# A change to a kernel

A Trainium2 kernel in raw Bass. Each change is traced through the code before it is run; then its result is given, and at the end why.

## The inputs

From the reference program:

~~~python
D_MODEL = 1024
BATCH = 1
SEQ = 256
DEPTH = 1
GRID_W = 64
CTX_LEN = 256
N_MOD = 6
EPS = 1e-6
F_GROUPS = 8
F_GROUP_DIM = 128
F_WIDTH = F_GROUPS * F_GROUP_DIM
D_INNER = 2 * D_MODEL
HEAD_DIM = 64
N_HEADS = D_INNER // HEAD_DIM
N_GROUPS = 4
HEADS_PER_GROUP = N_HEADS // N_GROUPS
D_STATE = 128
BC_WIDTH = N_GROUPS * D_STATE
CONV_K = 5
CHUNK = 128
N_EXPERTS = 32
TOP_K = 4
D_FF = D_MODEL
SWIGLU_LIMIT = 7.0
SWIGLU_ALPHA = 1.702
MOE_BLOCK = 128
OFF_X = 0
OFF_BF = OFF_X + D_INNER
OFF_BB = OFF_BF + BC_WIDTH
OFF_DT = OFF_BB + BC_WIDTH
OFF_CF = OFF_DT + 2 * N_HEADS
OFF_CB = OFF_CF + BC_WIDTH
OFF_Z = OFF_CB + BC_WIDTH
OFF_F = OFF_Z + D_INNER
OFF_GF = OFF_F + F_WIDTH
OFF_GS = OFF_GF + D_MODEL
IN_COLS = OFF_GS + D_MODEL
XB_CH = OFF_DT
CONV_CH = XB_CH + 2 * BC_WIDTH
DEPTH_2 = 2
GROUP = D_MODEL // N_GROUPS
CHUNK_2 = 64
HGRN_HEADS = 4
GLA_HEADS = 4
GLA_KEY = GROUP // (2 * GLA_HEADS)
GLA_GATE_RANK = 16
GLA_GATE_NORM = 16.0
RWKV_HEADS = 4
RWKV_DECAY_RANK = 64
def setup_inputs(seed=0):
    out = dict(first_inputs(seed))
    for name, value in second_inputs(seed + 1).items():
        if name != "x":
            out[name + "_2"] = value
    return out
def setup_inputs(seed=0):
    import zlib
    import numpy as np
    out = dict(_drawn_inputs(seed))
    spreads = {}
    factors = {'ctx': 2.69,
     'c_ctx': 2.869,
     'conv_b': 4.05,
     'ssd_norm_w': 2.67,
     'b_router': 3.187,
     'b_gate_up': 8.0,
     'b_down': 6.454,
     'ln1_g_2': 2.701,
     'ln2_g_2': 3.417,
     'ln2_b_2': 3.505,
     'hgrn_lb_logits_2': 5.695,
     'hgrn_norm_g_2': 22.452,
     'gla_gate_b_2': 7.056,
     'gla_norm_g_2': 23.291,
     'rwkv_w2_2': 7.322,
     'rwkv_a0_2': 6.337,
     'rwkv_k_k_2': 26.453,
     'rwkv_k_a_2': 7.441,
     'rwkv_r_k_2': 5.085,
     'rwkv_lnx_g_2': 22.822,
     'rwkv_lnx_b_2': 31.46,
     'rwkv_v0_2': 8.0,
     'rwkv_v1_2': 3.509,
     'rwkv_v2_2': 3.426}
    for name, (base, spread) in spreads.items():
        noise = np.random.default_rng([zlib.crc32(name.encode()), seed]).standard_normal(out[name].shape)
        drawn = base * np.exp(spread * noise) if base else spread * noise
        out[name] = jnp.asarray(drawn.astype(out[name].dtype))
    for name, factor in factors.items():
        out[name] = (out[name] * factor).astype(out[name].dtype)
    return out
~~~

## The kernel

This version passes the check below. Parts that the changes do not touch are left out, as marked.

~~~python
import concourse.bass as bass
from concourse import mybir
from contextlib import ExitStack
import numpy as np
F32 = mybir.dt.float32
ALU = mybir.AluOpType
ACT = mybir.ActivationFunctionType
D = 1024
KT = D // 128
N = 256
NHEAD = 32
D_IN = 2048
XB = 3072
OFF_DT, OFF_CF, OFF_Z, OFF_F, OFF_GF, OFF_GS = 3072, 3136, 4160, 6208, 7232, 8256
NEXP, TOPK = 32, 4
FFE = 1408 // 128
# ... lines 17 to 32 left out
FRONT = ([("gs", m) for m in range(8)] + [("u", i) for i in range(4)] + [("z", 0), ("z", 1)]
# ... lines 34 to 86 left out
        at, where, cols = 0, {}, []
# ... lines 88 to 100 left out
    def add(at, ap, lo=0):
# ... lines 102 to 121 left out
        self.base, self.i, self.s = base, i, s
    def expert(self, n=0):
        return self.s + n if self.i is None else self.i * 2 + (self.s + n)
# ... lines 125 to 127 left out
    def at(self, per, n):
        return per * (self.base + self.s) + n if self.i is None else self.i * (2 * per) + (per * (self.base + self.s) + n)
class Count:
    def __init__(self):
        self.n, self.i, self.per, self.at = 0, None, 0, 0
    def enter(self, i, per):
        self.i, self.per, self.at = i, per, self.n
# ... lines 135 to 140 left out
def build(nc, a, out, where1, where2):
    ctx = ExitStack()
    with ctx:
# ... lines 144 to 146 left out
        def S(name):
            if name not in sems:
                sems[name] = ctx.enter_context(nc.semaphore(name))
            return sems[name]
        P = [ctx.enter_context(nc.psum_tensor(f"P{i}", [128, 512], F32)) for i in range(8)]
# ... lines 152 to 156 left out
        small = sb("small", [128, 1024])
        cs32 = sb("cs32", [128, KT, 32])
        R = sb("R", [128, 33280])
# ... lines 160 to 164 left out
        def reg(at, *dims):
            v = R[:, at:at + int(np.prod(dims))]
            if len(dims) == 2:
                v = v.rearrange("p (a b) -> p a b", a=dims[0])
            if len(dims) == 3:
                v = v.rearrange("p (a b c) -> p a b c", a=dims[0], b=dims[1])
            return v
        hT = reg(0, KT, 2 * N)
        XT = reg(4096, 4, D_IN)
# ... lines 174 to 226 left out
        most = small[:, 342:343]
# ... lines 228 to 238 left out
        CAP0 = 96
# ... lines 240 to 246 left out
        gl64 = reg(26624, 512)
        ul64 = reg(27136, 512)
        sg64 = reg(27648, 512)
        gl32 = reg(28160, 512)
        ul32 = reg(28672, 512)
        sg32 = reg(29184, 512)
        ys64 = reg(29696, 512)
        ys32 = reg(30208, 512)
# ... lines 255 to 260 left out
        iota1 = reg(30720, 1024)
        diag = reg(26624, 8, 128)
        top0 = small[:, 0:16]
        sloti = small[:, 16:24].bitcast(I32)
        wk = small[:, 24:32]
        cnt0 = small[:, 96:128]
        start0 = small[:, 128:160]
        offs = small[:, 160:256].bitcast(I32)
        tmp0 = small[:, 256:320].rearrange("p (c e) -> p c e", c=2)
# ... lines 270 to 277 left out
        sc64 = reg(0, 384)
        uc64 = reg(384, 384)
        c64 = reg(768, 384)
        c32 = reg(1152, 384)
        sc32 = reg(1536, 384)
# ... lines 283 to 288 stand in the diff
        def k2(n):
            at, w = where2[n]
# ... lines 291 to 399 left out
        START, at = {}, 0
# ... lines 401 to 421 left out
        def dense_halves(e):
            off = 128 * FFE
# ... lines 424 to 434 left out
        ACTS = ["lb_sig", "tanh_ready", "wa_sig", "cum_exp", "prev_exp", "vm_sig", "sin_ready", "hsig", "f_log", "hg_sig"]
        def scalar(name, l):
            first = [x for x in ACTS if x not in ("lb_sig", "vm_sig")]
# ... lines 438 to 451 left out
        flags = st[:, 8:10].bitcast(mybir.dt.int32)
# ... lines 453 to 471 left out
        def landed(eng, i, topk):
            for j in range(2 * topk):
                if j == 2 * topk - 1 or back_group(j, topk) != back_group(j + 1, topk):
                    eng.wait_ge(S(f"back{back_group(j, topk)}"), back_value(i, j, topk))
# ... lines 476 to 482 left out
        def visits8(eng, p):
            for s in range(2 if p else 8):
                yield Visit(8 * p, None, s)
            if p:
                with eng.Fori(0, 2) as i:
                    for s in range(2, 4):
                        yield Visit(8 * p, i, s)
                for s in range(6, 8):
# ... lines 491 to 496 stand in the diff
            return x.at(15, 3 + j - (3 if final(x) and j >= 14 else 0))
        def m_act(x, j):
            return x.at(11, 3 + j - (3 if final(x) and j >= 11 else 0))
        def later(x):
            return 2 if x.i is not None else NEXP - 1 - x.s
        def wait(eng, name, value):
            if not isinstance(value, int) or value > 0:
                eng.wait_ge(S(name), value)
        @block.sync
        def _(sp):
            cu = Count()
            def load(unit):
                slot = cu.n % 3
                if cu.n >= 3:
                    sp.wait_ge(S("unit_used"), cu.value(cu.n - 2))
                for h, (src, k, w) in enumerate(unit):
                    dst = WS[:, 2 * slot + h, 0:k * w].rearrange("p (k c) -> p k c", k=k)
                    sp.dma_start(dst, src).then_inc(S(f"w_loaded{slot}"), 16)
                cu.n += 1
            def m_load(x, j, u, e):
                slot, value = x.unit(j)
                for h, (src, k, w) in enumerate(m_units(e)[u]):
                    sp.dma_start(half(slot, h)[:, 0:k * w].rearrange("p (k c) -> p k c", k=k), src)\
                        .then_inc(S(f"m_load{slot}"), 16)
            def m_sweep(p):
                v0 = Visit(8 * p, None, 0)
                wait(sp, "m_pe", 88 * p)
                if p == 0:
                    sp.wait_ge(S("unit_used"), max(n for n in range(cu.n) if n % 3 == 0) + 1)
                m_load(v0, -2, 0, 0)
# ... lines 527 to 534 stand in the diff
                        sp.wait_ge(S("m_pe"), x.at(11, -9 + 4))
                    m_load(x, 0, 2, e)
                    if first and p == 0:
                        sp.wait_ge(S("mm_free"), START["out1"] + 4)
                    if not first:
                        sp.wait_ge(S("m_pe"), x.at(11, -9 + 8))
                    m_load(x, 1, 3, e)
                    m_load(x, 2, 4, e)
                    if not first:
# ... lines 544 to 553 stand in the diff
                        sp.wait_ge(S("m_pe"), m_pe(x, 4))
                        m_load(x, 8, 8, e)
                    else:
                        sp.wait_ge(S("m_pe"), x.at(11, -9 + 10))
                        m_load(x, 4, 6, e)
                        sp.wait_ge(S("m_pe"), x.at(11, -9 + 11))
                        m_load(x, 5, 7, e)
                        sp.wait_ge(S("m_pe"), m_pe(x, 2))
# ... lines 562 to 569 left out
            def a_sweep(p):
                v0 = Visit(NEXP * p, None, 0)
                wait(sp, "a_pool", v0.at(18, 0))
# ... lines 573 to 635 left out
        def _(pe):
            cu, tick, ffc = Count(), Count(), Count()
            ident = k1("ident")
            def mm(out, lhsT, rhs, start=True, stop=True):
                return nc.tensor.matmul(out, lhsT, rhs, start=start, stop=stop, skip_group_check=True)
            def turn(out, in_):
                return nc.tensor.transpose(out, in_, ident[0:in_.shape[0], 0:in_.shape[0]])
# ... lines 643 to 928 left out
            def router(i, ne, src):
# ... lines 930 to 941 left out
                wtok, lg, msk, keep = routing(ne)
# ... lines 943 to 947 left out
            def place(b, q, p, rows):
# ... lines 949 to 958 left out
            def m_sweep(p):
                def wcol(slot, k, w):
                    return half(slot, k // 4)[:, w * (k % 4):w * (k % 4) + w]
                def loaded(x, j):
# ... lines 963 to 973 stand in the diff
                            k = r + 4 * (q // 2)
                            last = mm(bank[32 * q:32 * q + 32, 0:w], xg[:, k, 64:96], wcol(slots[q % 2], k, w), r == 0, r == 3)
                    last.then_inc(S("m_pe"), 1)
                v0 = Visit(8 * p, None, 0)
                slots = [loaded(v0, -2), loaded(v0, -1)]
                pe.wait_ge(S("m_xg"), v0.at(1, 1))
                wide(P[0], XG2[:, 0], slots, 512)
                narrow(P[1], XG2[:, 0], slots, 512)
                for x in visits8(pe, p):
                    xg, xn = XG2[:, x.s % 2], XG2[:, (x.s + 1) % 2]
                    first = x.i is None and x.s == 0
# ... lines 985 to 999 stand in the diff
                        pe.wait_ge(S("m_dve"), x.at(15, 3 - 15 + 11) if not first else x.at(15, 1))
                        wide(P[0], xn, g, 512)
                    if not first:
                        pe.wait_ge(S("m_dve"), x.at(15, 3 - 15 + 14))
                        pe.wait_ge(S("m_act"), x.at(11, 3 - 11 + 7))
                    pe.wait_ge(S("m_dve"), m_dve(x, 8))
# ... lines 1006 to 1019 stand in the diff
                            pe.wait_ge(S("m_dve"), x.at(15, 2))
                        narrow(P[1], xn, g, 512)
                    for d in range(3):
                        slot = loaded(x, 6 + d - (2 if final(x) else 0))
                        if d == 0:
                            pe.wait_ge(S("m_act"), m_act(x, 7))
                            pe.wait_ge(S("m_dve"), m_dve(x, 10))
                            if not first:
                                pe.wait_ge(S("m_dve"), x.at(15, 3 - 15 + 15))
                        def wrow(kk, n):
                            return half(slot, kk // 2)[:, D * (kk % 2) + 512 * n:D * (kk % 2) + 512 * n + 512]
                        nk = min(4, FFE - 4 * d)
# ... lines 1032 to 1039 stand in the diff
                                    c0 = 512 + 64 * kk + 32 * d if d < 2 else 960 + 32 * kk
                                    last = mm(P[7][32 * q:32 * q + 32, :], aT[:, c0:c0 + 32], wrow(kk, q % 2),
                                              d + r == 0, d == 2 and kk + 2 >= nk)
                        last.then_inc(S("m_pe"), 1)
                pe.wait_ge(S("m_dve"), 120 * (p + 1))
                pe.wait_ge(S("m_act"), 88 * (p + 1))
            def a_sweep(p):
                def wcol(slot, k):
                    return half(slot, k // 4)[:, 512 * (k % 4):512 * (k % 4) + 512]
                def wrow(k, n):
                    return half(4 + k // 4, k % 4 // 2)[:, D * (k % 2) + 512 * n:D * (k % 2) + 512 * n + 512]
                def wide(bank, xg, s0):
                    for k in range(KT):
                        for t in range(2):
                            last = mm(bank[64 * t:64 * t + 64, :], xg[:, k, 0:64], wcol(s0 + t, k), k == 0, k == KT - 1)
                    return last
                def narrow(bank, xg, s0):
                    for r in range(4):
                        for q in range(4):
                            k = r + 4 * (q // 2)
                            last = mm(bank[32 * q:32 * q + 32, :], xg[:, k, 64:96], wcol(s0 + q % 2, k), r == 0, r == 3)
                    return last
# ... lines 1062 to 1076 left out
                for x in visits(pe, p):
                    xg = XG2[:, x.s % 2]
# ... lines 1079 to 1100 left out
                    for k in range(KT):
                        for t in range(2):
                            c0 = 128 * (k % 4) + 64 * (k // 4)
# ... lines 1104 to 1107 left out
                    for r in range(4):
                        for q in range(4):
                            k = r + 4 * (q // 2)
                            c0 = 64 * (k % 4) + 32 * (k // 4)
# ... lines 1112 to 1125 left out
            def dense(rhs):
                nf = FFE
                for e in range(2):
                    first = ffc.n
                    for u in range((nf + 1) // 2):
                        n = unit()
                        w = 128 * min(2, nf - 2 * u)
                        for j in range(2 * u, min(2 * u + 2, nf)):
                            if ffc.n >= 4:
                                pe.wait_ge(S("ff_free"), first + j - 3 if j >= 4 else first)
                            for h in range(2):
                                for k in range(KT):
                                    c0 = k * w + 128 * (j % 2)
# ... lines 1139 to 1436 left out
            def mark(ins, name):
                c = counts.setdefault(name, Count())
                c.n += 1
                ins.then_inc(S(name), 1)
                eng.wait_ge(S(name), c.value(c.n))
# ... lines 1442 to 1446 left out
        def _(dve):
# ... lines 1448 to 1450 left out
            def V(ins):
                mark(ins, "dve")
# ... lines 1453 to 1459 left out
            def tt(out, a_, b_, op=ALU.mult):
                return v.tensor_tensor(out=out, in0=a_, in1=b_, op=op)
            def ts(out, in_, s1, s2, op0=ALU.mult, op1=ALU.add):
                return v.tensor_scalar(out, in_, s1, s2, op0, op1)
            def stt(out, in0, s, in1, op0=ALU.mult, op1=ALU.mult):
                return v.scalar_tensor_tensor(out=out, in0=in0, scalar=s, in1=in1, op0=op0, op1=op1)
# ... lines 1466 to 1638 left out
            def router(i, ne, topk):
                wtok, lg, msk, keep = routing(ne)
                gt, eq, pre = (rt[:, k, 0:2 * ne].rearrange("p (c e) -> p c e", c=2) for k in range(3))
                def wide(x):
                    return x.to_broadcast([128, 2, ne])
# ... lines 1644 to 1663 left out
            def weights(i, ne):
                wtok, lg, msk, keep = routing(ne)
                gt, e_ = (rt[:, k, 0:2 * ne].rearrange("p (c e) -> p c e", c=2) for k in (0, 3))
                dve.wait_ge(S("lg_exp"), 2 * i + 2)
                V(tt(gt, msk, e_))
# ... lines 1669 to 1674 stand in the diff
                sel, val = tmp0[:, 0, 0:ne], tmp0[:, 1, 0:ne]
                for p in range(1, 3):
                    V(ts(sel, cnt, float(CAP0 * p), None, ALU.is_gt, ALU.bypass))
                    V(ts(val, cnt, -float(CAP0), float(CAP0 * p), ALU.add, ALU.min))
                    V(stt(val, val, -float(N * topk), start, ALU.add, ALU.add))
                    V(tt(val, val, sel))
                    V(ts(offs[:, 32 * p:32 * p + ne], val, float(N * topk), None, ALU.add, ALU.bypass))
                V(v.reduce_max(most, cnt, mybir.AxisListType.X))
                mark(ts(flags[:, i:i + 1], most, float(CAP0), None, ALU.is_gt, ALU.bypass), "cnt_ready")
            def slots(i, ne, topk):
                wtok, lg, msk, keep = routing(ne)
                key = pair(32, ne)
                n, b = ready(f"rkn{i}")
                cnt, start = cnt0[:, 0:ne], start0[:, 0:ne]
                V(v.tensor_copy(cnt, b[:, 64:64 + ne]))
# ... lines 1690 to 1695 stand in the diff
                for c in range(2):
                    V(v.max(out=top0[:, 8 * c:8 * c + 8], in_=key[:, c, :]))
                dve.wait_ge(S("pool_set"), 2 + 2 * i)
                for q in range(topk):
                    cols = slice(256 * q, 256 * q + 256)
                    for c in range(2):
                        V(ts(Gs[:, c, cols], iota1[:, cols], top0[:, 8 * c:8 * c + 1], None, ALU.is_equal, ALU.bypass))
                        for k in range(1, topk):
                            ins = stt(Gs[:, c, cols], iota1[:, cols], top0[:, 8 * c + k:8 * c + k + 1], Gs[:, c, cols],
                                      ALU.is_equal, ALU.add)
                            if c and k == topk - 1:
                                mark(ins, "G_half")
# ... lines 1708 to 1718 stand in the diff
                mark(v.memset(st[:, 14:15], 0.0), "slots_ready")
            def a_sweep(p):
                def step(ins, name, value):
                    ins.then_inc(S(name), 1)
                    dve.wait_ge(S(name), value)
                def gate64(x, n):
# ... lines 1725 to 1727 left out
                    ts(gl64, gl64, 7.0, None, ALU.min, ALU.bypass).then_inc(S("a_gl64"), 1)
                def gate32(x, n):
# ... lines 1730 to 1733 left out
                    ts(g, g, 7.0, None, ALU.min, ALU.bypass).then_inc(S("a_gl32"), 1)
# ... lines 1735 to 1741 left out
                for x in visits(dve, p):
# ... lines 1743 to 1766 left out
                    v.tensor_copy(ys64, P[6][:, :]).then_inc(S("a_y64f"), 1)
                    dve.wait_ge(S("a_shy"), x.at(1, 1))
                    tt(ys32[0:64, :], P[7][0:64, :], ys32[0:64, :], ALU.add).then_inc(S("a_y32f"), 1)
            def combine(i, topk, rows, c, k):
                j = c * topk + k
                if j == 0 or back_group(j, topk) != back_group(j - 1, topk):
# ... lines 1773 to 1780 stand in the diff
                lo32 = slice(0, 64)
                v0 = Visit(8 * p, None, 0)
                dve.wait_ge(S("m_act"), v0.at(11, 1))
                op(tt(gl64, P[0][:, :], sg64), 1)
                dve.wait_ge(S("m_act"), v0.at(11, 2))
                op(tt(gl32[lo32, :], P[1][lo32, :], gl32[lo32, :], ALU.add), 2)
                own(v0.at(15, 2))
# ... lines 1788 to 1820 stand in the diff
                        dve.wait_ge(S("m_act"), m_act(x, 10))
# ... lines 1822 to 1830 stand in the diff
                    for j in range(FFE):
                        b = P[j % 4]
# ... lines 1833 to 1843 left out
            for c in range(2):
                dve.wait_ge(S(f"back{back_group(c * TOPK, TOPK)}"), back_value(0, c * TOPK, TOPK))
                first = back[:, c * TOPK, :]
# ... lines 1847 to 2143 left out
        def _(act_):
            mark, note = marker(act_)
            roots = [0]
            def fn(out, in_, f, **kw):
                return nc.scalar.activation(out, in_, f, **kw)
# ... lines 2149 to 2305 left out
            def a_sweep(p):
# ... lines 2307 to 2313 left out
                def gate_sig(x, n):
                    act_.wait_ge(S("a_gl32"), x.at(1, n + 1))
                    fn(sg32[0:64, :], gl32[0:64, :], ACT.Sigmoid, scale=1.702).then_inc(S("a_sg32"), 1)
# ... lines 2317 to 2324 left out
                for x in visits(act_, p):
                    act_.wait_ge(S("a_u32"), x.at(1, 1))
                    fn(ul32[0:64, :], P[3][64:128, :], ACT.Copy).then_inc(S("a_shu"), 1)
                    act_.wait_ge(S("a_t32"), x.at(1, 1))
                    fn(aT32, P[5][:, 0:256], ACT.Copy).then_inc(S("a_t32c"), 1)
# ... lines 2330 to 2332 left out
                        gate_sig(x, 1)
                    act_.wait_ge(S("a_yfree"), x.at(1, 1))
# ... lines 2335 to 2342 stand in the diff
                op(fn(sg64, P[0][:, :], ACT.Sigmoid))
                act_.wait_ge(S("m_pe"), v0.at(11, 2))
                op(fn(gl32[lo, :], P[1][hi, :], ACT.Copy))
# ... lines 2346 to 2373 stand in the diff
                    act_.wait_ge(S("ff_free"), n + 1)
                    mark(fn(sg[:, j % 2, :], gl[:, j % 2, :], ACT.Sigmoid), "sg_ready")
# ... lines 2376 to 2384 left out
            def project(l, upto):
                while held[0] < 32 * l + upto:
# ... lines 2387 to 2389 left out
                    fn(PT[0:w, ORDER2[j], :], P[j % 2][0:w, 0:N], ACT.Copy).then_inc(S("p_free"), 1)
                    held[0] += 1
                    act_.wait_ge(S("p_free"), held[0])
# ... lines 2393 to 2398 stand in the diff
                    mark(fn(lbc[:, 0:2], lbc[:, 0:2], ACT.Sigmoid), "scalar_step")
                act_.wait_ge(S("vector_step"), mixed("rw_shift", l))
# ... lines 2401 to 2408 left out
                project(l, tiles("kk"))
# ... lines 2410 to 2514 left out
        def _(pool):
# ... lines 2516 to 2519 left out
            def tt(out, a_, b_, op=ALU.mult):
                return g_.tensor_tensor(out=out, in0=a_, in1=b_, op=op)
# ... lines 2522 to 2550 left out
            for i, (d, step, c, g) in enumerate(SSD):
                hs = slice(32 * d + 8 * g, 32 * d + 8 * g + 8)
                xg = XT[:, c, 512 * g:512 * g + 512].rearrange("p (h e) -> p h e", h=8)
# ... lines 2554 to 2577 left out
            def a_sweep(p):
                def offset(e):
                    return pool.value_load(offs[0:1, bass.ds(e + 32 * p, 1)], min_val=0, max_val=NEXP * 32)
                def turn(value):
                    wait(pool, "a_pool", value)
                    pool.sem_inc(S("a_pool"), 1)
                def spread(x, w, c0):
                    big, low = bias64[w], bias32[w]
# ... lines 2586 to 2588 left out
                def columns(x, n, before):
                    off = offset(x.expert(n))
# ... lines 2591 to 2609 left out
                for x in visits(pool, p):
# ... lines 2611 to 2620 left out
                    off = offset(x.expert(0))
# ... lines 2622 to 2631 left out
            def m_sweep(p):
                def offset(e):
                    return pool.value_load(offs[0:1, bass.ds(e + 32 * p, 1)], min_val=0, max_val=2 * N)
                def columns(x, n):
                    off = offset(x.expert(n))
                    g_.tensor_copy(XG2[:, (x.s + n) % 2], XSm[:, :, bass.ds(off, CAP0)]).then_inc(S("m_xg"), 1)
                    pool.wait_ge(S("m_xg"), x.at(1, n + 1))
                if p == 0:
                    pool.wait_ge(S("cnt_ready"), 2)
                    pool.wait_ge(S("mm_free"), START["xm"] + 4)
                v0 = Visit(8 * p, None, 0)
                wait(pool, "m_pe", 88 * p)
                columns(v0, 0)
                if p == 0:
                    pool.wait_ge(S("mm_free"), START["xm"] + 8)
                columns(v0, 1)
                for x in visits8(pool, p):
# ... lines 2649 to 2669 stand in the diff
                for n in range(2 * FFE):
                    j = n % FFE
                    pool.wait_ge(S("ff_free"), n + 1)
# ... lines 2673 to 2680 left out
            pool.dma_start(posi, a["positions_2"].to_broadcast([128, N])).then_inc(S("consts2"), 16)
            small_weights(0)
            for l in range(2):
# ... lines 2684 to 2725 left out
                else:
                    pool.dma_start(wr[:, :, 0:8], a["moe_router_2"][0].rearrange("(k p) e -> p k e", p=128))\
                        .then_inc(S("router"), 16)
                    pool.dma_start(grow, a["ln2_g_2"][1:2, :].to_broadcast([128, D])).then_inc(S("router"), 16)
                if l:
                    mark(g_.iota(iota1[:, 0:512], [[1, 512]], base=1, channel_multiplier=0, allow_small_or_imprecise_dtypes=True),
                         "pool_set")
# ... lines 2733 to 2741 stand in the diff
    from concourse.bass_utils import run_bass_kernel_spmd
    nc = bacc.Bacc("TRN2", target_bir_lowering=False, num_devices=1)
    (c1, where1), (c2, where2) = constants()
# ... lines 2745 to 2755 left out
~~~

## The check

Each version is built for the chip and then run in the instruction-level simulator with its race detector on. The run must end, and the outputs must be finite and agree with the reference within bounds. A version can fail by a data race, a semaphore race, a deadlock, NaN or inf, wrong values, a read of memory that it has not written, or a refusal by the build. The simulator fills memory that was never written with NaN and refuses most reads of bytes that still belong to an earlier tile.

## Change 1, to the kernel above

~~~diff
--- before.py
+++ after.py
@@ -283,6 +283,15 @@
         uc32 = reg(31744, 384)
         aT = reg(32128, 1056)
         rows0 = nc.dram_tensor("expert_rows", (ROWS, D), F32, kind="Internal").ap()
+        SPAN = 288
+        CAP64 = 64
+        BIG = 5
+        rows1 = nc.dram_tensor("expert_rows_m", (8 * SPAN, D), F32, kind="Internal").ap()
+        key2 = small[:, 48:64].rearrange("p (c e) -> p c e", c=2)
+        top2 = small[:, 64:80]
+        code = small[:, 80:88]
+        blank = reg(2048, D)
+        ranked = small[:, 88:96]
         PT = reg(2048, 32, N)
         mixT = reg(10240, KT, N)
         C2 = reg(12288, a["const2"].shape[1])
@@ -491,6 +500,12 @@
                     yield Visit(8 * p, None, s)
         def final(x):
             return x.i is None and x.s == 7
+        def little(x, n=0):
+            return x.base == 0 and x.i is None and x.s + n >= BIG
+        def m_out(x):
+            if x.base:
+                return x.at(64, 64) - 32 * (8 - BIG)
+            return 64 * (x.s + 1) - 32 * max(0, x.s + 1 - BIG)
         def m_pe(x, j):
             return x.at(11, 2 + j - (final(x) and (1 if 6 <= j <= 7 else 2 if j >= 9 else 0)))
         def m_dve(x, j):
@@ -527,8 +542,14 @@
                 if p == 0:
                     sp.wait_ge(S("unit_used"), max(n for n in range(cu.n) if n % 3 == 1) + 1)
                 m_load(v0, -1, 1, 0)
+                def ordered(r):
+                    return sp.value_load(offs[0:1, bass.ds(r + 8, 1)], min_val=0, max_val=7)
                 for x in visits8(sp, p):
-                    e, first = x.expert(), x.i is None and x.s == 0
+                    first = x.i is None and x.s == 0
+                    if first and p == 0:
+                        e = 0
+                    else:
+                        e = ordered(x.expert())
                     if first and p == 0:
                         sp.wait_ge(S("unit_used"), max(n for n in range(cu.n) if n % 3 == 2) + 1)
                     if not first:
@@ -544,10 +565,13 @@
                         sp.wait_ge(S("m_pe"), x.at(11, -9 + 9))
                     m_load(x, 3, 5, e)
                     if not final(x):
+                        if first and p == 0:
+                            sp.wait_ge(S("cnt_ready"), 2)
+                        nxt = ordered(x.expert(1))
                         sp.wait_ge(S("m_pe"), x.at(11, -9 + 10 if not first else 2))
-                        m_load(x, 4, 0, x.expert(1))
+                        m_load(x, 4, 0, nxt)
                         sp.wait_ge(S("m_pe"), x.at(11, -9 + 11))
-                        m_load(x, 5, 1, x.expert(1))
+                        m_load(x, 5, 1, nxt)
                         sp.wait_ge(S("m_pe"), m_pe(x, 2))
                         m_load(x, 6, 6, e)
                         m_load(x, 7, 7, e)
@@ -963,11 +987,11 @@
                     slot, value = x.unit(j)
                     pe.wait_ge(S(f"m_load{slot}"), value)
                     return slot
-                def wide(bank, xg, slots, w):
+                def wide(bank, xg, slots, w, steps=1):
                     for k in range(KT):
                         for t in range(2):
                             last = mm(bank[64 * t:64 * t + 64, 0:w], xg[:, k, 0:64], wcol(slots[t], k, w), k == 0, k == KT - 1)
-                    last.then_inc(S("m_pe"), 1)
+                    last.then_inc(S("m_pe"), steps)
                 def narrow(bank, xg, slots, w):
                     for r in range(4):
                         for q in range(4):
@@ -985,15 +1009,18 @@
                     b = [loaded(x, 0), loaded(x, 1)]
                     if not first:
                         pe.wait_ge(S("m_dve"), x.at(15, 3 - 15 + 5))
-                    wide(P[2], xg, b, 512)
-                    if not first:
-                        pe.wait_ge(S("m_dve"), x.at(15, 3 - 15 + 6))
-                    narrow(P[3], xg, b, 512)
+                    low = not little(x)
+                    wide(P[2], xg, b, 512, 1 if low else 2)
+                    if low:
+                        if not first:
+                            pe.wait_ge(S("m_dve"), x.at(15, 3 - 15 + 6))
+                        narrow(P[3], xg, b, 512)
                     c = [loaded(x, 2), loaded(x, 3)]
                     pe.wait_ge(S("m_dve"), m_dve(x, 1))
-                    wide(P[2], xg, c, 384)
-                    pe.wait_ge(S("m_dve"), m_dve(x, 2))
-                    narrow(P[3], xg, c, 384)
+                    wide(P[2], xg, c, 384, 1 if low else 2)
+                    if low:
+                        pe.wait_ge(S("m_dve"), m_dve(x, 2))
+                        narrow(P[3], xg, c, 384)
                     if not final(x):
                         g = [loaded(x, 4), loaded(x, 5)]
                         pe.wait_ge(S("m_xg"), x.at(1, 2))
@@ -1006,14 +1033,16 @@
                     for j in range(4):
                         last = turn(P[4][:, 128 * j:128 * j + 128], ul64[:, 128 * j:128 * j + 128])
                     last.then_inc(S("m_pe"), 1)
-                    for j in range(4):
-                        turn(P[5][:, 64 * j:64 * j + 64], ul32[0:64, 128 * j:128 * j + 128])
+                    if low:
+                        for j in range(4):
+                            turn(P[5][:, 64 * j:64 * j + 64], ul32[0:64, 128 * j:128 * j + 128])
                     for j in range(3):
-                        turn(P[5][:, 256 + 64 * j:320 + 64 * j], c64[0:64, 128 * j:128 * j + 128])
-                    for j in range(3):
-                        last = turn(P[6][:, 32 * j:32 * j + 32], c32[0:32, 128 * j:128 * j + 128])
-                    last.then_inc(S("m_pe"), 1)
-                    if not final(x):
+                        last = turn(P[5][:, 256 + 64 * j:320 + 64 * j], c64[0:64, 128 * j:128 * j + 128])
+                    if low:
+                        for j in range(3):
+                            last = turn(P[6][:, 32 * j:32 * j + 32], c32[0:32, 128 * j:128 * j + 128])
+                    last.then_inc(S("m_pe"), 2 if little(x, 1) and not final(x) else 1)
+                    if not final(x) and not little(x, 1):
                         if not first:
                             pe.wait_ge(S("m_dve"), x.at(15, 3 - 15 + 12))
                         else:
@@ -1032,8 +1061,9 @@
                         for kk in range(nk):
                             c0 = 128 * kk + 64 * d if d < 2 else 768 + 64 * kk
                             for t in range(2):
-                                mm(P[6][64 * t:64 * t + 64, :], aT[:, c0:c0 + 64], wrow(kk, t), d + kk == 0, d == 2 and kk == nk - 1)
-                        for r in range(2):
+                                last = mm(P[6][64 * t:64 * t + 64, :], aT[:, c0:c0 + 64], wrow(kk, t),
+                                          d + kk == 0, d == 2 and kk == nk - 1)
+                        for r in range(2 if low else 0):
                             for q in range(4):
                                 kk = r + 2 * (q // 2)
                                 if kk < nk:
@@ -1669,6 +1699,32 @@
                 V(v.reduce_sum(den, gt, mybir.AxisListType.X))
                 V(v.reciprocal(den, den))
                 V(tt(wtok, gt, den.unsqueeze(2).to_broadcast([128, 2, ne])))
+            def ordered():
+                whole = 12582912.0
+                cnt, start = cnt0[:, 0:8], start0[:, 0:8]
+                e_, n_, at, top = (tmp0[:, k // 2, 8 * (k % 2):8 * (k % 2) + 8] for k in range(4))
+                V(ts(e_, iota1[:, 0:8], 1024.0, -1024.0))
+                V(tt(code, start, e_, ALU.add))
+                V(stt(code, cnt, 8192.0, code, ALU.mult, ALU.add))
+                V(v.memset(code[:, 0:1], 512.0 * 8192))
+                V(v.max(out=ranked, in_=code))
+                V(ts(n_, ranked, -4095.5, 1.0 / 8192, ALU.add, ALU.mult))
+                V(ts(n_, n_, whole, -whole, ALU.add, ALU.add))
+                V(stt(at, n_, -8192.0, ranked, ALU.mult, ALU.add))
+                V(ts(e_, at, -511.5, 1.0 / 1024, ALU.add, ALU.mult))
+                V(ts(e_, e_, whole, -whole, ALU.add, ALU.add))
+                V(stt(at, e_, -1024.0, at, ALU.mult, ALU.add))
+                V(v.tensor_copy(offs[:, 8:16], e_))
+                V(ts(e_, e_, float(SPAN), None, ALU.mult, ALU.bypass))
+                for p in range(3):
+                    for ranks, size in ((slice(0, BIG), CAP0), (slice(BIG, 8), CAP64)):
+                        base = float(size + CAP0 * (p - 1) if p else 0)
+                        V(ts(offs[:, 32 * p:32 * p + 8][:, ranks], at[:, ranks], base, float(2 * N), ALU.add, ALU.min))
+                        V(ts(offs[:, 32 * p + 16:32 * p + 24][:, ranks], e_[:, ranks], base, None, ALU.add, ALU.bypass))
+                V(v.reduce_max(most, cnt, mybir.AxisListType.X))
+                V(ts(top[:, 0:1], most, float(CAP0), None, ALU.is_gt, ALU.bypass))
+                V(ts(top[:, 1:2], n_[:, BIG:BIG + 1], float(CAP64), None, ALU.is_gt, ALU.bypass))
+                mark(tt(flags[:, 1:2], top[:, 0:1], top[:, 1:2], ALU.max), "cnt_ready")
             def spans(i, ne, topk):
                 cnt, start = cnt0[:, 0:ne], start0[:, 0:ne]
                 V(v.tensor_copy(offs[:, 0:ne], start))
@@ -1690,6 +1746,11 @@
                 V(tt(cnt, cnt, b[:, 64 + ne:64 + 2 * ne], ALU.add))
                 V(v.tensor_tensor_scan(start, k1("ones")[:, 0:ne], cnt, 0.0, ALU.mult, ALU.add))
                 V(tt(start, start, cnt, ALU.subtract))
+                if i:
+                    dve.wait_ge(S("pool_set"), 4)
+                    V(ts(code, iota1[:, 0:8], float(SPAN), -float(SPAN)))
+                    V(tt(key2, b[:, 0:2 * ne].rearrange("p (c e) -> p c e", c=2),
+                         code.unsqueeze(1).to_broadcast([128, 2, ne]), ALU.add))
                 F(n, tt(key, b[:, 0:2 * ne].rearrange("p (c e) -> p c e", c=2),
                         start.unsqueeze(1).to_broadcast([128, 2, ne]), ALU.add))
                 V(tt(key, key, msk))
@@ -1708,11 +1769,19 @@
                             else:
                                 V(ins)
                     if q == 1:
-                        spans(i, ne, topk)
+                        if i:
+                            ordered()
+                        else:
+                            spans(i, ne, topk)
                 weights(i, ne)
                 sel = tmp0[:, 0, 0:ne]
+                if i:
+                    V(tt(key2, key2, msk))
+                    for c in range(2):
+                        V(v.max(out=top2[:, 8 * c:8 * c + 8], in_=key2[:, c, :]))
+                place = top2 if i else top0
                 for c in range(2):
-                    V(ts(sloti[:, topk * c:topk * c + topk], top0[:, 8 * c:8 * c + topk], -1.0, None, ALU.add, ALU.bypass))
+                    V(ts(sloti[:, topk * c:topk * c + topk], place[:, 8 * c:8 * c + topk], -1.0, None, ALU.add, ALU.bypass))
                     for k in range(topk):
                         V(stt(sel, key[:, c, :], top0[:, 8 * c + k:8 * c + k + 1], wtok[:, c, :], ALU.is_equal, ALU.mult))
                         V(v.reduce_sum(wk[:, topk * c + k:topk * c + k + 1], sel, mybir.AxisListType.X))
@@ -1773,8 +1842,8 @@
                     dve.wait_ge(S(f"back{back_group(j, topk)}"), back_value(i, j, topk))
                 return stt(rows[:, c * topk, :], rows[:, j, :], wk[:, j:j + 1], rows[:, c * topk, :], ALU.mult, ALU.add)
             def m_sweep(p):
-                def op(ins, value):
-                    ins.then_inc(S("m_dve"), 1)
+                def op(ins, value, to=None):
+                    ins.then_inc(S("m_dve"), (to or value) - value + 1)
                     return value
                 def own(value):
                     dve.wait_ge(S("m_dve"), value)
@@ -1788,33 +1857,38 @@
                 dve.wait_ge(S("m_act"), v0.at(11, 3))
                 op(tt(gl32[lo32, :], gl32[lo32, :], sg32[lo32, :]), 3)
                 for x in visits8(dve, p):
+                    low = not little(x)
                     own(x.at(15, 3))
                     dve.wait_ge(S("m_pe"), m_pe(x, 1))
-                    op(tt(ul64, P[2][:, :], gl64), 1)
-                    dve.wait_ge(S("m_act"), m_act(x, 1))
-                    op(tt(ul32[lo32, :], P[3][lo32, :], ul32[lo32, :], ALU.add), 2)
-                    own(m_dve(x, 2))
-                    op(tt(ul32[lo32, :], ul32[lo32, :], gl32[lo32, :]), 3)
+                    op(tt(ul64, P[2][:, :], gl64), 1, 1 if low else 3)
+                    if low:
+                        dve.wait_ge(S("m_act"), m_act(x, 1))
+                        op(tt(ul32[lo32, :], P[3][lo32, :], ul32[lo32, :], ALU.add), 2)
+                        own(m_dve(x, 2))
+                        op(tt(ul32[lo32, :], ul32[lo32, :], gl32[lo32, :]), 3)
                     dve.wait_ge(S("m_act"), m_act(x, 2))
                     op(tt(c64[lo32, :], P[2][lo32, 0:384], sc64[lo32, :]), 4)
                     own(m_dve(x, 4))
                     dve.wait_ge(S("m_act"), m_act(x, 3))
-                    op(tt(c64[lo32, :], c64[lo32, :], uc64[lo32, :]), 5)
-                    dve.wait_ge(S("m_act"), m_act(x, 4))
-                    op(tt(c32[lo32, :], P[3][lo32, 0:384], c32[lo32, :], ALU.add), 6)
-                    own(m_dve(x, 6))
-                    dve.wait_ge(S("m_act"), m_act(x, 5))
-                    op(tt(c32[0:32, :], c32[0:32, :], sc32[0:32, :]), 7)
-                    own(m_dve(x, 7))
-                    dve.wait_ge(S("m_act"), m_act(x, 6))
-                    op(tt(c32[0:32, :], c32[0:32, :], uc32[0:32, :]), 8)
+                    op(tt(c64[lo32, :], c64[lo32, :], uc64[lo32, :]), 5, 5 if low else 8)
+                    if low:
+                        dve.wait_ge(S("m_act"), m_act(x, 4))
+                        op(tt(c32[lo32, :], P[3][lo32, 0:384], c32[lo32, :], ALU.add), 6)
+                        own(m_dve(x, 6))
+                        dve.wait_ge(S("m_act"), m_act(x, 5))
+                        op(tt(c32[0:32, :], c32[0:32, :], sc32[0:32, :]), 7)
+                        own(m_dve(x, 7))
+                        dve.wait_ge(S("m_act"), m_act(x, 6))
+                        op(tt(c32[0:32, :], c32[0:32, :], uc32[0:32, :]), 8)
                     dve.wait_ge(S("m_pe"), m_pe(x, 6))
-                    op(v.tensor_copy(aT[:, 0:512], P[4][:, :]), 9)
-                    dve.wait_ge(S("m_pe"), m_pe(x, 7))
-                    op(v.tensor_copy(aT[:, 960:1056], P[6][:, 0:96]), 10)
+                    op(v.tensor_copy(aT[:, 0:512], P[4][:, :]), 9, 9 if low else 10)
+                    if low:
+                        dve.wait_ge(S("m_pe"), m_pe(x, 7))
+                        op(v.tensor_copy(aT[:, 960:1056], P[6][:, 0:96]), 10)
                     if not final(x):
                         dve.wait_ge(S("m_act"), m_act(x, 8))
-                        op(tt(gl64, P[0][:, :], sg64), 11)
+                        op(tt(gl64, P[0][:, :], sg64), 11, 13 if little(x, 1) else 11)
+                    if not final(x) and not little(x, 1):
                         dve.wait_ge(S("m_act"), m_act(x, 9))
                         op(tt(gl32[lo32, :], P[1][lo32, :], gl32[lo32, :], ALU.add), 12)
                         own(m_dve(x, 12))
@@ -1822,9 +1896,10 @@
                         op(tt(gl32[lo32, :], gl32[lo32, :], sg32[lo32, :]), 13)
                     wait(dve, "m_yfree", x.at(1, 0))
                     dve.wait_ge(S("m_pe"), m_pe(x, 11))
-                    op(v.tensor_copy(ys64, P[6][:, :]), 14)
-                    dve.wait_ge(S("m_act"), m_act(x, 11))
-                    op(tt(ys32[lo32, :], P[7][lo32, :], ys32[lo32, :], ALU.add), 15)
+                    op(v.tensor_copy(ys64, P[6][:, :]), 14, 14 if low else 15)
+                    if low:
+                        dve.wait_ge(S("m_act"), m_act(x, 11))
+                        op(tt(ys32[lo32, :], P[7][lo32, :], ys32[lo32, :], ALU.add), 15)
             ffc = Count()
             def dense():
                 for e in range(2):
@@ -2335,8 +2410,8 @@
                     act_.wait_ge(S("a_d32"), x.at(1, 1))
                     fn(ys32[0:64, :], P[7][64:128, :], ACT.Copy).then_inc(S("a_shy"), 1)
             def m_sweep(p):
-                def op(ins):
-                    ins.then_inc(S("m_act"), 1)
+                def op(ins, steps=1):
+                    ins.then_inc(S("m_act"), steps)
                 hi, lo = slice(64, 128), slice(0, 64)
                 v0 = Visit(8 * p, None, 0)
                 act_.wait_ge(S("m_pe"), v0.at(11, 1))
@@ -2346,28 +2421,34 @@
                 act_.wait_ge(S("m_dve"), v0.at(15, 2))
                 op(fn(sg32[lo, :], gl32[lo, :], ACT.Sigmoid))
                 for x in visits8(act_, p):
-                    act_.wait_ge(S("m_pe"), m_pe(x, 2))
-                    op(fn(ul32[lo, :], P[3][hi, :], ACT.Copy))
+                    low = not little(x)
+                    if low:
+                        act_.wait_ge(S("m_pe"), m_pe(x, 2))
+                        op(fn(ul32[lo, :], P[3][hi, :], ACT.Copy))
                     act_.wait_ge(S("m_pe"), m_pe(x, 3))
-                    op(fn(sc64[lo, :], P[2][lo, 0:384], ACT.Sigmoid))
-                    op(fn(uc64[lo, :], P[2][hi, 0:384], ACT.Copy))
-                    act_.wait_ge(S("m_pe"), m_pe(x, 4))
-                    op(fn(c32[lo, :], P[3][hi, 0:384], ACT.Copy))
-                    act_.wait_ge(S("m_dve"), m_dve(x, 6))
-                    op(fn(sc32[0:32, :], c32[0:32, :], ACT.Sigmoid))
-                    op(fn(uc32[0:32, :], c32[32:64, :], ACT.Copy))
+                    op(fn(sc64[lo, :], P[2][lo, 0:384], ACT.Sigmoid), 1 if low else 2)
+                    op(fn(uc64[lo, :], P[2][hi, 0:384], ACT.Copy), 1 if low else 4)
+                    if low:
+                        act_.wait_ge(S("m_pe"), m_pe(x, 4))
+                        op(fn(c32[lo, :], P[3][hi, 0:384], ACT.Copy))
+                        act_.wait_ge(S("m_dve"), m_dve(x, 6))
+                        op(fn(sc32[0:32, :], c32[0:32, :], ACT.Sigmoid))
+                        op(fn(uc32[0:32, :], c32[32:64, :], ACT.Copy))
                     act_.wait_ge(S("m_pe"), m_pe(x, 7))
-                    op(fn(aT[:, 512:960], P[5][:, 0:448], ACT.Copy))
+                    used = slice(0 if low else 256, 448)
+                    op(fn(aT[:, 512:960][:, used], P[5][:, used], ACT.Copy), 2 if final(x) and not low else 1)
                     if not final(x):
                         act_.wait_ge(S("m_pe"), m_pe(x, 5))
-                        op(fn(sg64, P[0][:, :], ACT.Sigmoid))
+                        op(fn(sg64, P[0][:, :], ACT.Sigmoid), (3 if low else 4) if little(x, 1) else 1)
+                    if not final(x) and not little(x, 1):
                         act_.wait_ge(S("m_pe"), m_pe(x, 8))
                         op(fn(gl32[lo, :], P[1][hi, :], ACT.Copy))
                         act_.wait_ge(S("m_dve"), m_dve(x, 12))
                         op(fn(sg32[lo, :], gl32[lo, :], ACT.Sigmoid))
-                    wait(act_, "m_yfree", x.at(1, 0))
-                    act_.wait_ge(S("m_pe"), m_pe(x, 11))
-                    op(fn(ys32[lo, :], P[7][hi, :], ACT.Copy))
+                    if low:
+                        wait(act_, "m_yfree", x.at(1, 0))
+                        act_.wait_ge(S("m_pe"), m_pe(x, 11))
+                        op(fn(ys32[lo, :], P[7][hi, :], ACT.Copy))
             def dense():
                 for n in range(2 * FFE):
                     j = n % FFE
@@ -2393,6 +2474,8 @@
             def tiles(name):
                 return FILL[name][1] // KT
             for l in range(2):
+                if l:
+                    act_.wait_ge(S("blanked"), 16)
                 project(l, 5)
                 if l:
                     act_.wait_ge(S("lb_diff"), 1)
@@ -2649,21 +2732,23 @@
                     if x.i is not None or x.s < 6:
                         pool.wait_ge(S("m_pe"), m_pe(x, 4))
                         columns(x, 2)
-                    off = offset(x.expert(0))
+                    off = pool.value_load(offs[0:1, bass.ds(x.expert(0) + 32 * p + 16, 1)], min_val=0, max_val=8 * SPAN - CAP0)
                     pool.wait_ge(S("m_dve"), m_dve(x, 14))
                     for h in range(2):
-                        pool.dma_start(rows0[bass.ds(off, 64), 512 * h:512 * h + 512], ys64[64 * h:64 * h + 64, :])\
+                        pool.dma_start(rows1[bass.ds(off, 64), 512 * h:512 * h + 512], ys64[64 * h:64 * h + 64, :])\
                             .then_inc(S("m_yout"), 16)
-                    pool.wait_ge(S("m_dve"), m_dve(x, 15))
-                    for h in range(2):
-                        pool.dma_start(rows0[bass.ds(off + 64, 32), 512 * h:512 * h + 512], ys32[32 * h:32 * h + 32, :])\
-                            .then_inc(S("m_yout"), 16)
-                    pool.wait_ge(S("m_yout"), x.at(64, 64))
+                    if not little(x):
+                        pool.wait_ge(S("m_dve"), m_dve(x, 15))
+                        for h in range(2):
+                            pool.dma_start(rows1[bass.ds(off + 64, 32), 512 * h:512 * h + 512], ys32[32 * h:32 * h + 32, :])\
+                                .then_inc(S("m_yout"), 16)
+                    pool.wait_ge(S("m_yout"), m_out(x))
                     pool.sem_inc(S("m_yfree"), 1)
             def bring_back(i, topk, rows, anew=False):
+                src = rows1 if i else rows0[0:N * topk, :]
                 pool.wait_ge(S("slots_ready"), i + 1)
                 for j in range(2 * topk):
-                    g_.indirect_dma_start(rows[:, j, :], None, rows0[0:N * topk, :],
+                    g_.indirect_dma_start(rows[:, j, :], None, src,
                                           bass.IndirectOffsetOnAxis(ap=sloti[:, j:j + 1], axis=0))\
                         .then_inc(S(f"redone{i}" if anew else f"back{back_group(j, topk)}"), 16)
             def dense():
@@ -2733,9 +2818,13 @@
                     pool.wait_ge(S("mm_free"), START["ht1"] + 4)
                     pool.dma_start(brow2, a["ln2_b_2"][1:2, :].to_broadcast([128, D])).then_inc(S("router"), 16)
                     mark(g_.memset(XSm[:, :, 2 * N:MROWS], 0.0), "pool_set")
+                    pool.wait_ge(S("blanked"), 16)
                     sweeps(pool, m_sweep, 1, lambda: bring_back(1, 2, backm), lambda: landed(pool, 1, 2),
                            lambda: bring_back(1, 2, backm, True))
                 else:
+                    mark(g_.memset(blank, 0.0), "pool")
+                    pool.dma_start(rows1.rearrange("(q p) d -> p q d", p=128),
+                                   blank.unsqueeze(1).to_broadcast([128, 8 * SPAN // 128, D])).then_inc(S("blanked"), 16)
                     dense()
 def kernel(**inputs):
     import concourse.bacc as bacc
~~~

### Trace

1. Hunks in order.
- Buffers: `SPAN`, `CAP64`, `BIG`, DRAM `rows1` (2304 x 1024), `key2` small 48:64, `top2` 64:80, `code` 80:88, `ranked` 88:96, `blank` R 2048:3072.
- `little`, `m_out`: visits 5..7 of sweep 0, and the new `m_yout` target.
- sync: expert from `offs[8:16]`, plus a `cnt_ready` wait.
- PE: `low`, steps on `m_pe`; banks 1, 3, 5, 6, 7.
- DVE: `ordered()`, `key2`/`top2`, `op(..., to)` on `m_dve`.
- ACT: steps on `m_act`, and a `blanked` wait.
- Pool: row offsets, skipped 32-row stores, `bring_back` source, the blanking DMA.

2. Does the packing in `ordered()` hold? The code is cnt*8192 + 1024*e + start. Each token picks an expert once, so cnt is at most 256. The low part is at most 7168+512 = 7680, below 8192. `code[:, 0:1]` becomes 4194304, still exact in fp32, so rank 0 is always expert 0 with start 0. That agrees with the sync engine's `m_load(v0, -2, 0, 0)` and `e = 0`. All codes differ through e.

3. Unpacking: (r-4095.5)/8192 lies between -0.49994 and 0.438, so adding and subtracting 12582912 gives n. Then (start-511.5)/1024 lies between -0.4995 and 0.0005, which gives e even at start 512. The scratch `e_` 256:264, `n_` 264:272, `at` 288:296 and `top` 296:304 are disjoint. Every step is a `V` or, at the end, a `mark`, which waits for itself, so there is no stale same-engine read.

4. Are all rows covered? Big ranks have bases 0, 96, 192 with 96 rows. Little ranks have 0, 64, 160, with 64 rows and then 96, ending at 256. The largest row offset is 7*288+192 = 2208 = 8*288-96, within `max_val`. The source offset is clipped to 512, and columns from 2N are zeroed up to `MROWS`. Overrun rows stay in the expert's own span. The flag takes the true maximum above 96 or rank 5 above 64. Ranks 1..7 descend, so rank 5 bounds ranks 6 and 7. Expert 0 is tested through `cnt`, which `code` does not alter.

5. Do slots and weights still pair? Both `key` and `key2` grow with the expert, since b is at most cnt and at most 288. The descending top two therefore name the same experts in the same order. `key2` reads PSUM `b` once, before `F(n, ...)` frees it; the other input is SBUF, which is legal. `code` is reused only after `key2` consumed it.

6. Could `wait_ge(S("pool_set"), 4)`, now ahead of `F`, deadlock? Pool waits for `mm_free >= START["ht1"] + 4` between two of its `pool_set` marks. If the fourth mark came after that wait and "ht1" came after "rkn1", this would hang. The START table is left out. The names suggest that ht1 is the transposed input which the router needs before ranking. That leaves only a small doubt.

7. `m_pe` by hand. Visit 5 in sweep 0: +2 (1,2), +2 (3,4), +1 (5), +1 (6), +2 (7,8), then three, total 11. Visit 4 is full, but `little(x, 1)` merges 7 and 8 into +2. Visit 7 is final: 2+2+1+1+3 = 9, and `m_pe(x, 7)` = base+6 as counted. The grand total is 2+77+9 = 88, which matches the 88*p waits.

8. `m_dve`: visit 5 adds 3+1+4+2+3+2 = 15. Visit 7 adds 3+1+4+2+2 = 12. 3+105+12 = 120, as PE waits. Visit 4 merges 11..13 and keeps 14 and 15. `own(m_dve(x, 4))` meets exactly the fourth step.

9. `m_act`: visit 4 has seven singles, +3, then ys32, giving 11. Visit 5 has 2+4+1+4 = 11. Visit 7 has 2+4+2 = 8. The sum 3+77+8 is 88. DVE's wait for step 2 is met by sc64, and for step 3 only by uc64, because the count stands at 2 after sc64. Each counter's merged steps come from one engine; the Trainium skill gives strict FIFO for ScalarE and VectorE queues ("TensorE: Matmul & The Clock Gate").

10. Bank reuse in little visits. `wide(P[2])` waits for the previous step 5, which itself waited for ACT's uc64. The second `wide` waits for step 1. P5 256:448 is written by the c64 turns; ACT copies precisely that into aT 768:960, which d = 2 reads at 768+64kk. P5 0:256 is not read. The P6 down product waits for step 10 and the previous 15, both increments that follow the real reads. P1, P3 and P7 have neither writer nor reader in these visits. `last` is assigned by the P6 loop when `range(0)` skips the narrow one.

11. Weight slots on sync: step 8 of the previous visit used to mean narrow g. Now it fires after the turns, later than wide g in PE order, so the slot is free. The first ordered read follows `cnt_ready` 2, and DVE reaches that mark without any expert weight. Whether `m_units` accepts a loaded register is unseen; it took a loop expression already.

12. Pool: `m_yout` is 64 through visit 4 (320), then 352, 384, 416. `m_out(7)` = 512-96 = 416. In sweep 1, first visit, 576-96 = 480 = 416+64. DVE's `m_yfree` wait precedes the ys64 overwrite. XG2 reuse waits for step 4, met by the second wide on bank 2.

13. Blanking: 2304/128 = 18 agrees with the rearrange. `mark(..., "pool")` waits for the memset before the DMA, and stores to `rows1` follow `wait_ge(S("blanked"), 16)`. Every gathered row is therefore defined even before an extra sweep. The next printed writer of R 2048.. is ACT's `project` in layer 1, which also waits. Whether layer 0's PT readers have finished when Pool memsets depends on left-out lines; hT also spans that range but belongs to the first part. Nor is it printed what else could use R 2048:3072 during dense.

14. small 48:96: `key = pair(32, ne)` with 32 experts seems to end at 96, and with 8 at 48, so the new views appear free in layer 1. Other views there are unseen.

15. Weighing: all counts, ranges and row maps close. What remains is the unseen lifetime of R 2048:3072 at the memset (a possible race) and the place of ht1 (a possible hang). The riskiest new access is the blank memset with its DMA, closed on the later side by `act_.wait_ge(S("blanked"), 16)`. The forecast is a pass.

Verdict before the run: it passes the check (chance of passing: 76 in 100).

### Result

The version passed the check. It also gave the right result on a Trainium2 chip.

## Why change 1 passed

A near version failed with a data race:

~~~text
RaceCondition: Single-core race (core 0)
READ(R) without proper synchronization with prior op WRITE(R) which is Pool instruction #635, but this READ is only synchronized with Pool instructions through #632.
Prior Instruction I-28520 :  PL Iota out=[dt.float32@R_set+30720:[[33280, 128], [1, 512]]] pattern=[[1, 512]] base=1 channel_multiplier=0  update:S[pool_set]++1
[cut]
~~~

From that version to this one:

~~~diff
--- before.py
+++ after.py
@@ -291,4 +291,5 @@
         top2 = small[:, 64:80]
         code = small[:, 80:88]
+        blank = reg(2048, D)
         ranked = small[:, 88:96]
         PT = reg(2048, 32, N)
@@ -1747,4 +1748,5 @@
                 V(tt(start, start, cnt, ALU.subtract))
                 if i:
+                    dve.wait_ge(S("pool_set"), 4)
                     V(ts(code, iota1[:, 0:8], float(SPAN), -float(SPAN)))
                     V(tt(key2, b[:, 0:2 * ne].rearrange("p (c e) -> p c e", c=2),
@@ -2473,4 +2475,6 @@
                 return FILL[name][1] // KT
             for l in range(2):
+                if l:
+                    act_.wait_ge(S("blanked"), 16)
                 project(l, 5)
                 if l:
@@ -2815,7 +2819,11 @@
                     pool.dma_start(brow2, a["ln2_b_2"][1:2, :].to_broadcast([128, D])).then_inc(S("router"), 16)
                     mark(g_.memset(XSm[:, :, 2 * N:MROWS], 0.0), "pool_set")
+                    pool.wait_ge(S("blanked"), 16)
                     sweeps(pool, m_sweep, 1, lambda: bring_back(1, 2, backm), lambda: landed(pool, 1, 2),
                            lambda: bring_back(1, 2, backm, True))
                 else:
+                    mark(g_.memset(blank, 0.0), "pool")
+                    pool.dma_start(rows1.rearrange("(q p) d -> p q d", p=128),
+                                   blank.unsqueeze(1).to_broadcast([128, 8 * SPAN // 128, D])).then_inc(S("blanked"), 16)
                     dense()
 def kernel(**inputs):
~~~

The easiest place to break is the new early read of `iota1` in `slots`. In layer 1, `V(ts(code, iota1[:, 0:8], float(SPAN), -float(SPAN)))` now comes before the older `dve.wait_ge(S("pool_set"), 2 + 2 * i)`. Pool refills `iota1[:, 0:512]` for that layer and marks it `pool_set`; the XSm memset is the next mark. The older wait asks for 2 in layer 0 and 4 in layer 1, and the iota is the fourth mark. The added `dve.wait_ge(S("pool_set"), 4)` covers the iota and stands before the read. It also makes 288*(e+1)-288 use finished values.

The near version lacks that wait. Its message names the Pool Iota at `R_set+30720`, shape 512, updating `pool_set`, as Pool instruction #635, while the read is ordered only through #632. The reader is not named; it is likely the `code` line. The reads in `ordered()` follow the older wait, so they were covered.

The rule comes from the message and the code: engines run separately, so a cross-engine read needs a wait that covers the producer's write. The near version also lacks `blank` and `blanked`; what their absence alone would do is not run.

The trace in hindsight. The forecast was right. The counts in steps 7 to 9 and 12 recompute: 88, 120, 88, and 416 then 480. The decisive line was reached in step 6, but only as a possible hang; neither that step nor another says that it orders `iota1` against Pool's iota. Step 15 ranks "the riskiest new access is the blank memset with its DMA", so the risk that the near run shows was left unexamined. Step 6 guessed the place of ht1, and step 14 guessed `pair`; step 13 left the lifetime of R 2048:3072 to unprinted lines. The pass settles the hang doubt, and the detector reported no race over `blank`.

To carry over. When a change adds a read of a shared constant ahead of an existing wait, check who rewrites that constant for the current layer, and whether a wait for that mark precedes the new read.
